# A change to a kernel

A Trainium2 kernel in Tile. Each change is traced through the code before it is run; then its result is given, and at the end why.

## The inputs

From the reference program:

~~~python
D_MODEL = 1024
BATCH = 1
SEQ = 1024
DEPTH = 1
DEC_BATCH = 1
DEC_SEQ = 2048
PAST_LEN = 128
N_META = 16
GRID_W = 64
EPS = 1e-6
NEG = -1e30
NA_HEADS = 8
NA_HEAD_DIM = 64
NA_WIDTH = NA_HEADS * NA_HEAD_DIM
NA_WIN_ROWS = 8
NA_WIN_COLS = 16
NA_QBLOCK = 16
NA_KCOLS = 32
ML_HEADS = 4
ML_HEAD_DIM = 128
ML_WIDTH = ML_HEADS * ML_HEAD_DIM
ML_CHUNK = 64
ML_CONV = 3
SPLITS = (NA_WIDTH, NA_WIDTH, NA_WIDTH, NA_WIDTH, 2 * ML_WIDTH, ML_WIDTH, ML_WIDTH, ML_WIDTH, 4 * ML_HEADS, 2 * D_MODEL)
N_IN = sum(SPLITS)
SPLIT_IDX = tuple(int(s) for s in np.cumsum(SPLITS)[:-1])
GATE_OFF = 4 * NA_WIDTH + 5 * ML_WIDTH
kernel_name = 'hybrid_na_mlstm_encoder'
_drawn_inputs = setup_inputs
def setup_inputs(seed: int = 0) -> dict:
    key = jax.random.key(seed)
    ks = jax.random.split(key, 16)
    f32 = jnp.float32
    nrm = jax.random.normal
    x_prompt = nrm(ks[0], (BATCH, SEQ, D_MODEL), f32)
    x_sample = nrm(ks[1], (DEC_BATCH, DEC_SEQ, D_MODEL), f32)
    meta_tokens = nrm(ks[2], (N_META, D_MODEL), f32)
    g_pre = 1.0 + 0.02 * nrm(ks[3], (DEPTH, D_MODEL), f32)
    w_in = nrm(ks[4], (DEPTH, D_MODEL, N_IN), f32) * (D_MODEL ** -0.5)
    b_in = 0.02 * nrm(ks[5], (DEPTH, N_IN), f32)
    fb = jnp.linspace(3.0, 6.0, ML_HEADS, dtype=f32)
    b_in = b_in.at[:, GATE_OFF + ML_HEADS:GATE_OFF + 2 * ML_HEADS].add(fb)
    b_in = b_in.at[:, GATE_OFF + 3 * ML_HEADS:GATE_OFF + 4 * ML_HEADS].add(fb)
    na_rpb = 0.1 * nrm(ks[6], (DEPTH, NA_HEADS, 2 * NA_WIN_ROWS - 1, 2 * NA_WIN_COLS - 1), f32)
    ml_conv_w = nrm(ks[7], (DEPTH, ML_CONV, 2 * ML_WIDTH), f32) * (ML_CONV ** -0.5)
    ml_head_g = 1.0 + 0.02 * nrm(ks[8], (DEPTH, ML_WIDTH), f32)
    w_a = nrm(ks[9], (DEPTH, NA_WIDTH, D_MODEL), f32) * (NA_WIDTH ** -0.5)
    w_b = nrm(ks[10], (DEPTH, ML_WIDTH, D_MODEL), f32) * (ML_WIDTH ** -0.5)
    w_out = nrm(ks[11], (DEPTH, D_MODEL, D_MODEL), f32) * (D_MODEL ** -0.5)
    g_post = 1.0 + 0.02 * nrm(ks[12], (DEPTH, D_MODEL), f32)
    return {'x_prompt': x_prompt, 'x_sample': x_sample, 'meta_tokens': meta_tokens, 'g_pre': g_pre,
            'w_in': w_in, 'b_in': b_in, 'na_rpb': na_rpb, 'ml_conv_w': ml_conv_w, 'ml_head_g': ml_head_g,
            'w_a': w_a, 'w_b': w_b, 'w_out': w_out, 'g_post': g_post}
def setup_inputs(seed=0):
    import zlib
    import numpy as np
    out = dict(_drawn_inputs(seed))
    spreads = {}
    factors = {'na_rpb': 17.943, 'ml_head_g': 13.156, 'g_post': 12.096}
    for name, (base, spread) in spreads.items():
        noise = np.random.default_rng([zlib.crc32(name.encode()), seed]).standard_normal(out[name].shape)
        drawn = base * np.exp(spread * noise) if base else spread * noise
        out[name] = __import__('jax').numpy.asarray(drawn.astype(out[name].dtype))
    for name, factor in factors.items():
        out[name] = (out[name] * factor).astype(out[name].dtype)
    return out
~~~

## The kernel

This version passes the check below. Parts that the changes do not touch are left out, as marked.

~~~python
from collections import deque
from contextlib import ExitStack
import numpy as np
import concourse.bass as bass
import concourse.tile as tile
from concourse import mybir
F32 = mybir.dt.float32
F32R = mybir.dt.float32r
I32 = mybir.dt.int32
AF = mybir.ActivationFunctionType
ALU = mybir.AluOpType
PSUM = bass.MemoryType.PSUM
DRAM = bass.MemoryType.DRAM
P = 128
TCARGS = dict(schedule_with_timeline_sim=True)
D = 1024
KT = D // P
NM = 16
NIN = 6672
TP, TS = 1024, 2048
SEQLEN = (TP, TS)
EPS = 1e-6
NEG = -(2.0 ** 100)
BIG = 1e30
C_NQ, C_NK, C_NV, C_NZ = 0, 512, 1024, 1536
C_MQ, C_MK, C_MV, C_MZ, C_MO, C_GA, C_GB = 2048, 2560, 3072, 3584, 4096, 4624, 5648
NB_FM = 52
RPB_BASE, RPB_W = 4 * 32 + 16, 15 * 32 + 16
HALF = 528
WU = 264
CB = 2
BL = CB * P
LO_DVE = (0, 1)
BANKS = dict(pj=3, tr=2, sc=1, sm=2)
FIRST = (("S", ((0, 0, (C_NQ, C_NZ, C_GA, C_GA + 512, C_GA + 1024, C_GA + 1536)),
                (1, 0, (C_MQ, C_MK, C_NQ, C_NK, C_NZ)), (1, 1024, (C_MQ, C_MK, C_NQ, C_NK, C_NZ)))),)
PLAN = ((0, 0, "akt"),) + FIRST + ((1, 0, "Gt"), (1, 1024, "Gth"), (1, 0, "h"), ("f", 0, 0), ("f", 0, 1), ("f", 1, 0), ("f", 1, 1), ("f", 1, 2), ("f", 1, 3))
STEPS = (("ml", 0, (), 0.5), ("na", 0, (0, 1), 0.88), ("ml", 1, (), 0.5), ("na", 1, (0, 1, 2, 3), 0.58))
KC0 = (0, 8, 24, 40)
KCN = (24, 32, 32, 24)
OFFC = (15, 7, 7, 7)
S_K = 0.5 * 128 ** -0.5
MAGIC = float(0x5F3759DF)
FM_COLS = [c + P * j for c in (C_NQ, C_NK, C_NZ, C_MQ, C_MK) for j in range(4)] + [C_GA + P * j for j in range(16)]
TM_COLS = [(C_NV, 256), (C_NV + 256, 256), (C_MV, 256), (C_MV + 256, 256), (C_MZ, 256), (C_MZ + 256, 256), (C_MO, WU), (C_MO + WU, WU)]
def _weight_units():
    return ([("i", x, P) for x in FM_COLS] + [("t", *c, a) for c in TM_COLS for a in range(2)]
            + [("m", f, P) for f in range(KT)] + [("o", c, a) for c in range(4) for a in range(2)])
def _row_types(R):
    out = []
    for t in range(R // 8):
        if t == 0:
            out.append((0, 0, 11))
        elif t == R // 8 - 1:
            out.append((2, R - 12, 12))
        else:
            out.append((1, 8 * t - 4, 15))
    return out
def _consts():
    onehot = np.zeros((64, 4, 8, 16), np.float32)
    for cb in range(4):
        for ic in range(16):
            c0 = min(max(cb * 16 + ic - 8, 0), 48)
            onehot[c0, cb, :, ic] = 1.0
    for ir in range(8):
        onehot[49 + ir, :, ir, :] = 1.0
    masks = np.zeros((3, 64, 16, 64), np.float32)
    R = 32
    for typ, tl in ((0, 0), (1, 1), (2, R // 8 - 1)):
        _, lo, n = _row_types(R)[tl]
        slots = list(range(lo, lo + n))
        slots = [None] + slots if typ == 2 else slots + [None]
        for si, row in enumerate(slots):
# ... lines 74 to 80 left out
            for ir in range(8):
                r0 = min(max(tl * 8 + ir - 4, 0), R - 8)
                if row is not None and not r0 <= row < r0 + 8:
                    masks[typ, 49 + ir, si] = NEG
# ... lines 85 to 88 left out
    trimask = np.where(np.stack([le, ge]), 0.0, -BIG).astype(np.float32)
    return dict(
        onehot=onehot.reshape(64, 512),
        masks=masks.reshape(3, 64, 1024),
# ... lines 93 to 96 left out
def _bc(ap, off, n, parts=P):
    return bass.AP(tensor=ap.tensor, offset=ap.offset + off, ap=[[0, parts], [1, n]])
NBW = 4
C512, C256 = 0.235, 0.12
A_NA, A_D, A_A, A_G = 1.1, 1.63, 1.82, 1.3
class K:
    def __init__(self, tc, ins, outs):
        self.tc, self.nc = tc, tc.nc
        self.xs = []
        self.i, self.o = ins, outs
        self.wreq, self.wraw, self.wrdy, self.wout = deque(), deque(), deque(), 0
        self.wseen, self.wkept, self.xkept = set(), {}, {}
        self.rwait = {}
        self.xput, self.turn, self.last, self.turns = deque(), 0, None, False
        self.need = False
        self.bg, self.XF, self.XS, self.sb, self.staged = deque(), {}, {}, {}, deque()
        self.hold, self.early = deque(), True
    def rsqrt8(self, pool, v, shape):
        nc = self.nc
        y = pool.tile(shape, F32, name="nwy", bufs=2)
        t = pool.tile(shape, F32, name="nwt", bufs=2)
        nc.vector.tensor_scalar(y.bitcast(I32), v.bitcast(I32), 1, None, op0=ALU.logical_shift_right)
        nc.vector.tensor_scalar(y.bitcast(I32), y.bitcast(I32), -1.0, MAGIC, op0=ALU.mult, op1=ALU.add)
        for n in range(3):
            nc.vector.scalar_tensor_tensor(t, y, 0.25 ** n, y, op0=ALU.mult, op1=ALU.mult)
            nc.vector.tensor_tensor(t, t, v, op=ALU.mult)
            nc.vector.scalar_tensor_tensor(y, t, 3.0, y, op0=ALU.subtract, op1=ALU.mult)
        return y
    def behind(self, *ins):
        for x in ins:
            self.tc.keep_in_program_order(x)
    def psum(self, tag, shape):
        return self.pp.tile(shape, F32, name=tag, tag=tag, bufs=BANKS[tag])
    def mm3(self, out, ah, al, bh, bl, start=True, stop=True, **more):
        mm = self.nc.tensor.matmul
        mm(out, ah, bh, start=start, stop=False, **more)
        mm(out, ah, bl, start=False, stop=False, **more)
        mm(out, al, bh, start=False, stop=stop, **more)
    def setup(self, ctx):
        tc, nc, i = self.tc, self.nc, self.i
        self.cp = cp = ctx.enter_context(tc.tile_pool(name="cp", bufs=1))
        self.dp = dp = ctx.enter_context(tc.tile_pool(name="dp", bufs=1, space=DRAM))
        self.pp = ctx.enter_context(tc.tile_pool(name="pp", bufs=2, space=PSUM))
        self.ident = cp.tile([P, P], F32, name="ident")
        nc.sync.dma_start(self.ident, i["eye"])
        warm = cp.tile([P, 1], F32, name="warm")
        nc.gpsimd.memset(warm, 0.0)
        nc.scalar.activation(warm, warm, AF.Square)
        self.ones = cp.tile([P, P], F32, name="ones")
# ... lines 146 to 148 left out
        for _ in range(4):
            nc.tensor.matmul(p, self.ones, o, start=True, stop=True)
    def gain(self, name):
        g = self.wp.tile([P, D], F32, name="gain", bufs=1)
        self.nc.sync.dma_start(g, _bc(self.i[name], 0, D))
        return g
    def setup2(self):
        nc, i, cp, dp = self.nc, self.i, self.cp, self.dp
        self.bfm = cp.tile([P, NB_FM], F32, name="bfm")
        nc.sync.dma_start(self.bfm, i["b_fm"])
        self.bfh = cp.tile([P, NB_FM], F32, name="bfh")
        nc.vector.tensor_scalar(self.bfh, self.bfm, 0.5, None, op0=ALU.mult)
        self.cw = cp.tile([P, 24], F32, name="cw")
# ... lines 162 to 164 left out
        self.hg = cp.tile([P, 4], F32, name="hg")
        nc.sync.dma_start(self.hg, i["head_g"])
        nc.vector.tensor_scalar(self.hg, self.hg, -0.125, None, op0=ALU.mult)
        t = lambda n, s: dp.tile(s, F32, name=n)
# ... lines 169 to 185 left out
    def wload(self, most=2):
        while self.wreq and sum(x[1] is not None for x in self.wraw) < most:
            key, src, nk, w = self.wreq.popleft()
            raw = None
            if key[0] == "s":
                raw = self.sload(*key[1:])
            elif key not in self.wseen:
                self.wseen.add(key)
                raw = self.wrp[0].tile([P, 4 * WU], F32, name="wraw", bufs=self.wrp[1])
                self.nc.sync.dma_start(raw[:, :nk * w], src)
            self.wraw.append((key, raw, nk, w))
    def wpump(self, most=NBW, parts=1, copy=None):
        nc, wp = self.nc, self.wp
        self.wload()
        while self.wraw and self.wout < most:
            key, raw, nk, w = self.wraw.popleft()
            n = nk * w
            hi = wp.tile([P, 4 * WU], F32R, name="whi", bufs=NBW)
            lo = wp.tile([P, 4 * WU], F32R, name="wlo", bufs=NBW)
# ... lines 205 to 211 left out
            else:
# ... lines 213 to 220 left out
                for x, part in ((hi, "h"), (lo, "l")):
                    d = self.dp.tile([P, n], F32, name=f"w{part}{len(self.wkept)}")
# ... lines 223 to 229 left out
    def wflush(self, most=99):
        for _ in range(min(most, len(self.hold))):
            d, x = self.hold.popleft()
            self.nc.sync.dma_start(d[:, :], x)
    def wtake(self, n):
        self.wpump()
        return [self.wrdy.popleft() for _ in range(n)]
    def wdone(self, n=1):
        self.wout -= n
        self.wpump()
    def rsum(self, xs, res, first=None):
        nc, wp = self.nc, self.wp
        ss = wp.tile([P, 5], F32, name="ss", bufs=2)
        nc.gpsimd.memset(ss, 1.0)
        todo = list(enumerate(xs))
        if first:
            todo.insert(0, (len(xs), first))
        for q, (xr, n) in todo:
            junk = wp.tile([P, D], mybir.dt.bfloat16, name="xsq", tag="thT", bufs=1)
            nc.scalar.activation(junk[:n], xr[:n], AF.Square, accum_out=ss[:n, q:q + 1])
            yield
        m = len(todo)
        nc.vector.tensor_scalar(ss[:, :m], ss[:, :m], 1.0 / D, EPS, op0=ALU.mult, op1=ALU.add)
        res.append(self.rsqrt8(wp, ss[:, :m], [P, m]))
        yield
    def rdiag(self, r, xr):
        dg = xr[:, :512].rearrange("p (q t) -> p q t", q=4)
        for q in range(4):
            if q % 2:
                self.nc.scalar.activation(dg[:, q], self.ident, AF.Copy, scale=r[:, q:q + 1])
            else:
                self.nc.vector.tensor_scalar(dg[:, q], self.ident, r[:, q:q + 1], None, op0=ALU.mult)
        return dg.rearrange("p q t -> p (q t)")
    def rrows(self, dg, out, tag):
        p = self.psum(tag, [P, 512])
        self.nc.tensor.matmul(p, self.ones, dg, start=True, stop=True)
        self.nc.scalar.activation(out, p, AF.Copy)
    def xparts(self):
        while self.xput:
            self.nc.sync.dma_start(*self.xput.popleft())
        return [self.wp.tile([P, KT, HALF], F32R, name=n, bufs=2) for n in ("xh", "xl")]
    def xsplit(self, x, xt, e, base, gpre):
        nc = self.nc
        for k in (2 * e, 2 * e + 1):
            g, v = gpre[:, k:k + 1], xt[:, k % 2]
            h = x[0][:, k, base:base + v.shape[1]]
            nc.scalar.activation(h, v, AF.Copy, scale=g)
            nc.vector.scalar_tensor_tensor(x[1][:, k, base:base + v.shape[1]], v, g, h.bitcast(F32), op0=ALU.mult, op1=ALU.subtract)
    def tokens(self, s, t0, js, pool, n):
        src = self.i["x_prompt" if s == 0 else "x_sample"]
        out = []
        for j in js:
            xr = pool.tile([P, D], F32, name="xr", bufs=n)
            self.nc.sync.dma_start(xr, src[t0 + P * j:t0 + P * (j + 1), :])
            out.append((xr, P))
        return out
    def xtload(self, s, t0, e, pool, n):
        xt = pool.tile([P, 2, 512], F32, name="xt", tag="xr", bufs=n)
        self.nc.sync.dma_start(xt, self.i["xt"][2 * s + t0 // 512, e].rearrange("p (k t) -> p k t", k=2))
        return xt
    def opening(self, xp):
        nc, wp, cp = self.nc, self.wp, self.cp
        self.gpre = cp.tile([P, KT], F32, name="gpre")
        nc.sync.dma_start(self.gpre, self.i["g_pre"])
        nc.vector.tensor_scalar(self.gpre, self.gpre, -0.125, None, op0=ALU.mult)
        xm = cp.tile([P, KT, NM], F32, name="xm")
# ... lines 296 to 300 left out
        mt = xp.tile([P, D], F32, name="xr", bufs=9)
# ... lines 302 to 323 left out
        for _ in self.rsum(toks, res, (mt, NM)):
            pass
        self.rc = cp.tile([P, 9], F32, name="rc")
        self.rr = wp.tile([P, 2, 512], F32, name="rr", tag="gain", bufs=1)
        self.rm = cp.tile([P, NM], F32, name="rm")
        dt = wp.tile([P, HALF], F32, name="dt", tag="thT", bufs=1)
# ... lines 330 to 335 left out
        def rows():
            self.rrows(dg, self.rr[:, 0], "sm")
            p = self.psum("sm", [P, 512])
            nc.tensor.matmul(p[:, :NM], self.ones[:NM], dm, start=True, stop=True)
            nc.scalar.activation(self.rm, p[:, :NM], AF.Copy)
        self.rwait[0, 0] = rows
    def build_half(self, s, t0, res):
        nc, wp = self.nc, self.wp
        if (s, t0) in self.xkept:
# ... lines 345 to 347 left out
            for name, part in zip(("xh", "xl"), self.xkept[s, t0]):
                x.append(wp.tile([P, KT, HALF], F32R, name=name, bufs=2))
# ... lines 350 to 352 left out
            res.append(tuple(x))
            return
        if (s, t0) in self.XF:
            xts = [self.xfload(self.XF[s, t0], e) for e in range(4)]
# ... lines 357 to 365 left out
            self.xkeep(s, t0, x)
            return
        if s == 0:
            xts = self.xnext or [self.xtload(s, t0, e, wp, 4) for e in range(4)]
# ... lines 370 to 375 left out
            if not self.done:
                p = self.psum("sm", [P, 512])
                nc.tensor.matmul(p[:, :KT], self.ident, g, start=True, stop=True)
                g = self.cp.tile([P, KT], F32, name="gx")
# ... lines 380 to 392 left out
            def rows():
                self.rrows(dg, self.rr[:, 1], "sm")
                self.xp.close()
            self.rwait[s, t0] = rows
        else:
# ... lines 398 to 403 left out
            rr = wp.tile([P, 512], F32, name="rx", tag="thT", bufs=1)
# ... lines 405 to 421 left out
    def xkeep(self, s, t0, x):
        where = [j for j, g in enumerate(PLAN) if g[:2] == (s, t0 // 1024 * 1024)]
        self.XF.pop((s, t0), None)
        if where[-1] - where[0] >= len(where):
            self.xkept[s, t0] = []
            for x, part in zip(x, "hl"):
                d = self.dp.tile([P, KT, 512], F32, name=f"x{part}{s}_{t0}")
                self.xput.extend((d[:, k, :], x[:, k, :512].bitcast(F32)) for k in range(KT))
                self.xkept[s, t0].append(d)
    def beside(self):
        self.turn += 1
        if self.bg and self.turn % 2 == 0:
            if next(self.bg[0], "end") == "end":
                self.bg.popleft()
        if self.xput and self.turn % 2:
            self.nc.sync.dma_start(*self.xput.popleft())
    def fm_evac(self, col, s, t0, meta, chunks, ps):
# ... lines 439 to 441 left out
        st = wp.tile([P, HALF], F32, name="st", bufs=4)
        m = NM if meta else 0
        n = 512 + m
        for (c0, c1), p in zip(chunks, ps):
# ... lines 446 to 454 left out
            elif C_NZ <= col < C_MQ:
                zb = wp.tile([P, HALF], F32, name="st", bufs=4)
# ... lines 457 to 476 left out
        if meta and C_NK <= col < C_NV:
            km = wp.tile([P, 64], F32, name="km", bufs=1)
# ... lines 479 to 482 left out
    def fm_half(self, col, w, x, s, t0, meta, done=None, tags=None, late=None):
# ... lines 484 to 489 left out
        ps = [self.psum(next(tags), [P, 512]) for _ in chunks] if tags else []
        nq = len(chunks)
        step = 2 if nq == 1 else 4
        order = [(q, k) for q in range(nq) for k in range(KT)] if tags is None else [(q, k) for k in range(KT) for q in range(nq)]
        for j, (q, k) in enumerate(order):
            c0, c1 = chunks[q]
            if q == len(ps):
                ps.append(self.psum("pj", [P, 512]))
            self.mm3(ps[q][:, :c1 - c0], w[0][:, k, :], w[1][:, k, :], x[0][:, k, c0:c1], x[1][:, k, c0:c1],
                     start=k == 0, stop=k == KT - 1)
            if j == len(order) - 1:
                if done:
                    done()
# ... lines 503 to 509 left out
    def tm_unit(self, col, halves, wd):
        nc, wp = self.nc, self.wp
        ws = self.wtake(2)
        bb = wp.tile([P, WU], F32, name="bb", bufs=2)
        nc.sync.dma_start(bb[:, :wd], _bc(self.i["b_in"], col, wd))
        todo = []
        for x, s, t0, meta in halves:
            base = NM if meta else 0
            todo += [(x, s, base + 2 * P * j, P, 2, t0 + 2 * P * j) for j in range(2)]
            if meta and not (C_MZ <= col < C_GA - wd):
                todo.append((x, s, 0, NM, 1, None))
        for j, (x, s, c, n, cnt, tok) in enumerate(todo):
            st = wp.tile([P, 2, WU], F32, name="stT", bufs=4)
            for a in range(cnt):
# ... lines 524 to 526 left out
                for k in range(KT):
# ... lines 528 to 532 left out
                    if k == 3:
                        if j == len(todo) - 1 and a == cnt - 1:
                            self.wdone()
                        yield 12 * C256
                if j == len(todo) - 1 and a == cnt - 1:
                    self.wdone()
                if s == 0:
# ... lines 540 to 546 left out
    def tm_store(self, col, wd, s, n, cnt, tok, st):
        nc, wp = self.nc, self.wp
        def rows(d, c0, c1, lo):
            return d[lo:lo + n * cnt, c0:c1].rearrange("(a p) c -> p a c", p=n)
        f = col % 512
        if C_MZ <= col < C_MO:
            th = wp.tile([P, 2, WU], F32, name="thT", bufs=1)
# ... lines 554 to 556 left out
        elif col >= C_MO:
            c0 = col - C_MO
            no = min(wd, 512 - c0)
            if wd > no:
                g = wd - no
# ... lines 562 to 585 left out
    def prebuild(self, s, t0):
        nc, wp, dp = self.nc, self.wp, self.dp
        rr = self.rr
        if s:
            rr = wp.tile([P, 2, 512], F32, name="rr", tag="gain", bufs=1)
# ... lines 591 to 599 left out
        for c in range(2):
            self.XF[s, t0 + 512 * c] = dp.tile([P, KT, 512], F32, name=f"xf{s}_{t0 + 512 * c}")
        xf = [self.XF[s, t0 + 512 * c] for c in range(2)]
        xs = self.XS[s, t0] = [dp.tile([P, 4, 512], F32, name=f"xs{s}_{t0}_{j}") for j in range(4)]
        for e in range(2):
# ... lines 605 to 616 left out
            s1 = self.s0.tile([P, 2, 512], F32, name="s1", bufs=1)
# ... lines 618 to 629 left out
    def xfload(self, d, e):
        xt = self.wp.tile([P, 2, 512], F32, name="xt", tag="xr", bufs=4)
        self.nc.sync.dma_start(xt, d[:, 2 * e:2 * e + 2, :])
        return xt
    SORDER = (1, 6, 5, 2, 7, 4, 3)
    def sstage(self, s, t0, u):
        a1, a2 = self.XF[s, t0], self.XF[s, t0 + 512]
        s1, s2, s3, s4 = self.XS[s, t0]
        d, e = {1: (a1, 0), 2: (a1, 2), 3: (s4, 0), 4: (a2, 2), 5: (s1, 0), 6: (s2, 0), 7: (s3, 0)}[u]
        self.staged.append([self.xfload(d, e), self.xfload(d, e + 1)])
    def sfactor(self, u):
        nc = self.nc
        xh, xl = self.sf[u]
        for j, x in enumerate(self.staged.popleft()):
            h = xh[:, 2 * j:2 * j + 2]
            self.behind(nc.scalar.activation(h, x, AF.Copy))
            self.behind(nc.vector.tensor_tensor(xl[:, 2 * j:2 * j + 2], x, h.bitcast(F32), op=ALU.subtract))
    def sbegin(self, s, t0):
# ... lines 648 to 653 left out
        r = [self.s0.tile([P, KT, 512], F32R, name=n) for n in ("r0h", "r0l")]
        q = [self.s0.tile([P, 4, 512], F32R, name=n) for n in ("r1h", "r1l")]
# ... lines 656 to 664 left out
    def sorder(self, visits):
        n = sum(len(v[2]) for v in visits)
        out = [(0, u) for u in (1, 6, 5, 2, 7)]
        for m in range(1, n):
            out += [(m, 1), (m - 1, 4), (m - 1, 3), (m, 6), (m, 5), (m, 2), (m, 7)]
        return out + [(n - 1, 4), (n - 1, 3)]
    def sload(self, n, u):
        c = self.sdq[n][2]
        u0 = self.unit["i", c, P]
        b = self.sb.setdefault(n, {})
        def get(i, j, pool, name, tag, bufs):
            x = pool.tile([P, 4 * WU], F32, name=name, tag=tag, bufs=bufs) if tag == "wraw" else pool.tile([P, 2 * 512], F32, name=name, tag=tag, bufs=bufs)
            x = x[:, :1024].rearrange("p (a c) -> p a c", a=2)
            for a in range(2):
                self.nc.sync.dma_start(x[:, a], self.i["wu"][u0 + j + 2 * a, :, 512 * i:512 * i + 512])
            b[i, j] = x
# ... lines 681 to 685 left out
        elif u == 2:
            get(1, 0, self.s0, "b21", "b21", 1)
        return True
    def ssum(self, n, u):
        b, sub = self.sb[n], lambda *x: self.behind(self.nc.vector.tensor_tensor(*x, op=ALU.subtract))
        if u == 6:
            sub(b[0, 0], b[0, 1], b[0, 0])
            b["t"] = self.s0.tile([P, 2, 512], F32, name="t2", bufs=1)
            sub(b["t"], b[1, 1], b[0, 0])
        elif u == 7:
            sub(b[0, 1], b[1, 1], b[0, 1])
        elif u == 4:
            sub(b["t"], b[1, 0], b["t"])
        return {1: b[0, 0], 6: b.get("t"), 5: b[0, 0], 2: b.get((1, 0)), 7: b[0, 1], 4: b.get("t"), 3: b.get((1, 1))}[u]
    def scol(self, col):
        bi = (col // P) if col < 4608 else 36 + (col - 4624) // P
        return self.bfm[:, bi:bi + 1]
    def sout(self, col, s, t, st):
        if C_MQ <= col < C_MV:
            dst, lo = (self.MQ if col < C_MK else self.MK)[s][(col % 512) // P], NM + t
        elif col >= C_GA:
            dst, lo = self.GT[s][(col - C_GA) // P], t
        else:
            dst, lo = (self.NQ, self.NK, None, self.NZ)[col // 512][s][(col % 512) // P], t
        self.nc.sync.dma_start(dst[:, lo:lo + 512], st[:, :512])
    def ssnap(self, p, col):
        x = self.wp.tile([P, 2, WU], F32, name="sn", tag="stT", bufs=4).rearrange("p a c -> p (a c)")[:, :512]
        self.nc.scalar.activation(x, p, AF.Identity, bias=self.scol(col))
        return x
    def sadd(self, p, x, col, s, t):
        nc = self.nc
        st = self.wp.tile([P, HALF], F32, name="st", bufs=4)
        o = st[:, :512]
        if col < C_NK:
            v = lambda y: y.rearrange("p (r b c) -> p r b c", r=8, b=4)
            nc.vector.tensor_tensor(o.rearrange("p (b r c) -> p r b c", r=8, b=4), v(p), v(x), op=ALU.add)
        else:
            nc.vector.tensor_tensor(o, p, x, op=ALU.add)
        if C_NZ <= col < C_MQ:
            th = self.wp.tile([P, HALF], F32, name="st", bufs=4)[:, :512]
            nc.scalar.activation(th, o, AF.Tanh, scale=0.5)
            nc.vector.scalar_tensor_tensor(o, th, 1.0, o, op0=ALU.add, op1=ALU.mult)
        elif col >= C_GA:
            nc.scalar.activation(o, o, AF.Tanh, scale=0.5)
        self.sout(col, s, t, st)
    def sdirect(self, p, col, s, t):
        nc = self.nc
        st = self.wp.tile([P, HALF], F32, name="st", bufs=4)
# ... lines 734 to 736 left out
        b = self.scol(col)
        if col < C_NK:
            nc.scalar.activation(o.rearrange("p (b r c) -> p r b c", r=8, b=4), p.rearrange("p (r b c) -> p r b c", r=8, b=4),
                                 AF.Identity, bias=b)
        elif C_NZ <= col < C_MQ:
            th = self.wp.tile([P, HALF], F32, name="st", bufs=4)[:, :512]
            nc.scalar.activation(th, p, AF.Tanh, bias=bh, scale=0.5)
            nc.scalar.activation(o, p, AF.Identity, bias=b)
            nc.vector.scalar_tensor_tensor(o, th, 1.0, o, op0=ALU.add, op1=ALU.mult)
        elif col >= C_GA:
            nc.scalar.activation(o, p, AF.Tanh, bias=bh, scale=0.5)
        else:
# ... lines 749 to 751 left out
        s, t0, c, _ = self.sdq[n]
# ... lines 753 to 770 left out
    def sstream(self, visits, nxt):
        nc = self.nc
        x = [self.wp.tile([P, KT, HALF], F32R, name=n, bufs=2) for n in ("xh", "xl")]
# ... lines 774 to 776 left out
        self.sq = {}
        ends = [j == len(self.sdq) - 1 or self.sdq[j + 1][3] != self.sdq[j][3] for j in range(len(self.sdq))]
        after = None
        seen = 0
        for n, u in self.sorder(visits):
            s, t0, c, v = self.sdq[n]
            if u == 1:
                q = self.sq[n] = dict(done=set())
                for a in range(2):
                    q["C", a] = self.psum(("pj", "pj", "pj", "sc")[(2 * n + a) % 4], [P, 512])
                if n == 0 and len(visits) > 1:
                    self.bg.append(self.prebuild(*visits[1][:2]))
                if ends[n]:
                    while self.bg:
                        if next(self.bg[0], "end") == "end":
                            self.bg.popleft()
                    if v + 1 < len(visits):
                        for w in (1, 6):
                            self.sstage(*visits[v + 1][:2], w)
# ... lines 796 to 813 left out
            if ends[n]:
                if v + 1 < len(visits):
                    if u == 3 and v + 2 < len(visits):
                        self.bg.append(self.prebuild(*visits[v + 2][:2]))
                    vs, vt = visits[v + 1][:2]
# ... lines 819 to 825 left out
        for _ in after:
# ... lines 827 to 829 left out
    def layout(self, cols):
        tiles = lambda *x: [c + P * j for c in x for j in range(4)]
        fm = dict(a=tiles(C_MQ, C_MK), k=tiles(C_NK), q=tiles(C_NQ), z=tiles(C_NZ), G=tiles(C_GA, C_GA + 512), h=tiles(C_GA + 1024, C_GA + 1536), t=[])
        tm = dict(t=[(C_MO, WU), (C_MO + WU, WU)] + [(c, 256) for c in (C_MV, C_MV + 256, C_MZ, C_MZ + 256, C_NV, C_NV + 256)])
        f, t = sum((fm[c] for c in cols), []), sum((tm.get(c, []) for c in cols), [])
        jobs = [("fm", f[j:j + 4]) for j in range(0, len(f), 4)]
        return jobs[:1] + [("tm", c) for c in t] + jobs[1:]
    def requests(self):
        self.unit = unit = {k: j for j, k in enumerate(_weight_units())}
        for item in PLAN:
            if item[0] == "S":
                for n, u in self.sorder(item[1]):
                    self.wreq.append((("s", n, u), None, KT, P))
                continue
            s, t0, cols = item
            if s == "f":
                keys = [("m", f, P) for f in range(KT)] + [("o", c, a) for c in range(4) for a in range(2)]
            else:
                keys = []
                for kind, c in self.layout(cols):
                    keys += [("i", x, P) for x in c] if kind == "fm" else [("t", *c, a) for a in range(2)]
            for k in keys:
                nk, w = (KT, P) if k[0] in "im" else (4, k[2] if k[0] == "t" else 256)
                self.wreq.append((k, self.i["wu"][unit[k], :, :nk * w], nk, w))
    def spread(self, gen, chunks, until=None):
        steps = 22 if until is None else 12
        def side(last=False):
            nonlocal acc, over
            acc += steps / chunks
            while not over and (acc >= 1.0 or last):
                acc -= 1.0
                x = next(gen, "end")
                over = x == "end" or (until is not None and x == until)
                if x == "wait":
                    break
        acc, over = 0.0, False
        return side
    def group(self, s, t0, meta, cols, reuse, nxt):
        todo = [(s, t0, meta), (s, t0 + 512, False)]
        jobs = self.layout(cols)
        nb = None
        for j, (kind, c) in enumerate(jobs):
            if j == 1 and s == 0:
                self.sx = ExitStack()
                self.s0 = self.sx.enter_context(self.tc.tile_pool(name="s0", bufs=1, side="right", reuse_waits="tile"))
                self.bg.append(self.prebuild(0, 0))
            if kind == "tm":
                for cost in self.tm_unit(c[0], [(x,) + h for x, h in zip(self.xs, todo)], c[1]):
                    yield cost
                    self.beside()
                if s and jobs[j + 1][0] != "tm":
                    self.done |= {(c, s, t0) for c in "mn"}
                continue
            ws = self.wtake(len(c))
            last = j == len(jobs) - 1
            for hf in range(2):
                side = None
# ... lines 887 to 930 left out
    def twice(self, out, d, r0, c0):
        for a in (0, 64):
            self.nc.sync.dma_start(out[a:a + 64], d[r0:r0 + 64, c0:c0 + out.shape[1]])
    def na(self, s, rts):
        tc, nc, i = self.tc, self.nc, self.i
        rows = _row_types(SEQLEN[s] // 64)
        with tc.tile_pool(name=f"na{s}{rts[0]}", bufs=1, side="right", reuse_waits="tile") as np_:
            self.qB = [np_.tile([P, 4, P], F32R, name=f"qB{j}") for j in range(2)]
            self.kx = [np_.tile([P, 16, 64], F32R, name=f"kx{j}") for j in range(2)]
            self.gts = [np_.tile([P, 17, 48], F32, name=f"gt{j}") for j in range(2)]
# ... lines 941 to 945 left out
            heads = [(rt, pr, hh) for rt in rts for pr in range(4) for hh in range(2)]
            n = len(heads)
            prep = self.na_prep(np_, s, rows, heads, 0)
            for k in range(6):
# ... lines 950 to 955 left out
            ready = {}
            for u in range(len(units) + 3):
                if u < len(units):
                    j, cb = units[u]
                    if cb == 0:
# ... lines 961 to 967 left out
                yield A_NA
                if u < len(units):
                    self.na_scale(np_, ready[u])
                    if cb:
                        next(prep, None)
                yield A_NA
                if 2 <= u <= len(units) + 1:
                    self.na_turn(np_, ready[u - 2], rows)
                    if u < len(units) and cb >= 2:
                        next(prep, None)
                yield A_NA
# ... lines 979 to 981 left out
    def na_bias(self, rows, heads, j):
        rt, pr, hh = heads[j]
        typ, _, nr = rows[rt]
        g0 = (5, 1, 0)[typ]
        a, b = max(g0, 1), min(g0 + nr + 1, 16)
        self.nc.sync.dma_start(self.gts[j % 2][:, a:b, :], self.i["rpb"][2 * pr + hh, :, a - 1:b - 1, :])
    def na_prep(self, np_, s, rows, heads, j):
# ... lines 989 to 993 left out
        qr = np_.tile([P, 512], F32, name="qr", bufs=1)
        stk = np_.tile([P, 4, P], F32R, name="stk", bufs=2)
# ... lines 996 to 998 left out
        kr = np_.tile([P, 16, 64], F32, name="kr", bufs=1)
        kd = np_.tile([P, 16, 64], F32R, name="kd", bufs=2)
# ... lines 1001 to 1004 left out
        if hh == 0:
            self.vr = np_.tile([P, 8, P], F32, name="vr", bufs=1)
# ... lines 1007 to 1010 left out
            self.zt = np_.tile([P, 512], F32, name="zt", bufs=2)
            nc.sync.dma_start(self.zt, self.NZ[s][pr][:, rt * 512:(rt + 1) * 512])
            self.yg = np_.tile([P, 512], F32, name="yg", bufs=2)
# ... lines 1014 to 1025 left out
        vt = np_.tile([P, 8, 2, 64], F32R, name="vt", bufs=2)
# ... lines 1027 to 1032 left out
    def na_scores(self, np_, unit, rows):
# ... lines 1034 to 1036 left out
        typ, _, nr = rows[rt]
# ... lines 1038 to 1045 left out
        pr_ = np_.tile([P, 512], F32, name="prb", bufs=3)
        mx = np_.tile([P, 1], F32, name="mx", bufs=4)
        nc.vector.tensor_tensor_reduce(
            out=so, in0=so, in1=gt[:, g0:g0 + ns, c0:c0 + kn],
            op0=ALU.add, op1=ALU.min, scale=-1.0, scalar=3.0e38, accum_out=mx)
        sm = np_.tile([P, 1], F32, name="sm", bufs=4)
        nc.scalar.activation(pr_[:, :N].rearrange("p (b a c) -> p b a c", b=nb, c=8),
# ... lines 1053 to 1055 left out
    def na_scale(self, np_, unit):
        nc = self.nc
        pr_, sm, N, _ = unit[3]
        nc.vector.reciprocal(sm, sm)
        nc.vector.tensor_scalar(pr_[:, :N], pr_[:, :N], sm, None, op0=ALU.mult)
    def na_turn(self, np_, unit, rows):
        nc = self.nc
        pr_, _, N, nb = unit[3]
        ks = N // nb
        pt = self.psum("tr", [P, 4, P])
        for ch in range(nb):
            nc.tensor.transpose(pt[:ks, ch, :], pr_[:, ch * ks:(ch + 1) * ks], self.ident)
        pts = np_.tile([P, 4, 2, P], F32R, name="pts", bufs=2)
        nc.scalar.activation(pts[:ks, :nb, 0, :], pt[:ks, :nb], AF.Copy)
        nc.vector.tensor_tensor(pts[:ks, :nb, 1, :], pt[:ks, :nb], pts[:ks, :nb, 0, :].bitcast(F32), op=ALU.subtract)
        unit[4] = pts
    def na_out(self, np_, unit, s):
        nc = self.nc
        (stk, qb, kd, vt, yg, zt), (rt, pr, hh), cb, (_, _, N, nb), pts = unit[:5]
# ... lines 1075 to 1084 left out
        if hh and cb == 3:
            nc.vector.tensor_tensor(yg, yg, zt, op=ALU.mult)
            nc.sync.dma_start(self.YA[s][rt][pr][:, :], yg)
            self.done.add(("na", s, rt, pr))
    def ml_gates(self, s, keep, mp, res):
        nc = self.nc
        T = SEQLEN[s]
        NC_ = 1 + T // P
        NR = 4 * NC_
        t = lambda n, sh, dt=F32, bufs=1: mp.tile(sh, dt, name=n, bufs=bufs)
        kt = lambda n: keep.tile([P, NC_, 4], F32, name=n, bufs=1)
# ... lines 1096 to 1107 left out
        for d in range(2):
            nc.scalar.activation(e[:, d], gv[:, d, 1], AF.Abs)
            nc.vector.tensor_scalar(lf[:, d], gv[:, d, 1], 0.0, None, op0=ALU.min)
        nc.scalar.activation(fl(e), fl(e), AF.Exp, scale=-1.0)
        ln = t("g_ln", [P, 2, NC_, 4])
# ... lines 1113 to 1122 left out
        def one(d):
# ... lines 1124 to 1138 left out
            rv = (lambda x: x) if d == 0 else (lambda x: x[:, ::-1])
            nc.vector.tensor_tensor_scan(out=rv(cm), data0=rv(aR), data1=rv(aR), initial=-3.0e38, op0=ALU.max, op1=ALU.max)
            end = P - 1 if d == 0 else 0
            pg = self.psum("sm", [P, 512])
# ... lines 1143 to 1154 left out
            for h in range(4):
                w = slice(h, NR, 4)
                nc.vector.tensor_tensor_scan(out=rv(me[:, w]), data0=rv(rg[:, w]), data1=rv(ra[:, w]), initial=0.0,
                                             op0=ALU.add, op1=ALU.max)
            if d == 0:
                nc.vector.tensor_copy(mpv[:, 4:], me[:, :NR - 4])
# ... lines 1161 to 1167 left out
            uR = t("g_uR", [NR, P], bufs=2)
            nc.vector.tensor_scalar(uR, cm, mpc, -1.0, op0=ALU.max, op1=ALU.mult)
            nc.sync.dma_start(self.UD[s][d][:, :], uR)
            uend = t("g_ue", [NR, 1], bufs=2)
# ... lines 1172 to 1203 left out
    def conv_load(self, mp, src, c0, n, T):
        nc = self.nc
        L = NM + T
        raw = mp.tile([P, BL + 2], F32, name="raw", bufs=3)
        a, b = max(c0 - 1, 0), min(c0 + n + 1, L)
        if a > c0 - 1:
            nc.gpsimd.memset(raw[:, 0:1], 0.0)
        if b < c0 + n + 1:
            nc.gpsimd.memset(raw[:, n + 1:n + 2], 0.0)
        nc.sync.dma_start(raw[:, a - c0 + 1:b - c0 + 1], src[:, a:b])
        return raw
    def conv(self, mp, raw, h, is_k, n):
        nc = self.nc
        w0 = (12 if is_k else 0) + 3 * h
        w = [self.cw[:, w0 + j:w0 + j + 1] for j in range(3)]
        c = mp.tile([P, BL], F32, name="cv", bufs=1)
        nc.scalar.activation(c[:, :n], raw[:, 0:n], AF.Copy, scale=w[0])
        yield
        for j in (1, 2):
            nc.vector.scalar_tensor_tensor(c[:, :n], raw[:, j:j + n], w[j], c[:, :n], op0=ALU.mult, op1=ALU.add)
        th = mp.tile([P, BL], F32, name="th", bufs=1)
        nc.scalar.activation(th[:, :n], c[:, :n], AF.Tanh, scale=0.5 / (S_K if is_k else 0.5))
        yield th, c
    def ml(self, s):
        tc, nc = self.tc, self.nc
        T = SEQLEN[s]
        NB = T // BL
        with tc.tile_pool(name=f"mg{s}", bufs=1, side="right", reuse_waits="tile") as keep:
            with tc.tile_pool(name=f"mt{s}", bufs=1, side="right", reuse_waits="tile") as mp:
                self.tri = keep.tile([P, 2, P], F32, name="tri")
                nc.sync.dma_start(self.tri, self.i["tri"])
                self.trim = keep.tile([P, 2, CB, P], F32, name="trim")
# ... lines 1236 to 1239 left out
            with tc.tile_pool(name=f"ml{s}", bufs=1, side="right", reuse_waits="tile") as mp:
                self.vas = [mp.tile([P, CB, 130], F32, name=f"va{j}") for j in range(3)]
# ... lines 1242 to 1245 left out
                def step():
                    for x in tuple(norms):
                        if next(x, "end") == "end":
                            norms.remove(x)
# ... lines 1250 to 1262 left out
    def vload(self, mp, s, h, tok, np_, nch):
        nc = self.nc
        va = self.vas[0]
        self.vas = self.vas[1:] + [va]
        nc.sync.dma_start(va[:np_, :nch, 0:P],
                          self.MV[s][tok:tok + np_ * nch, h * P:(h + 1) * P].rearrange("(c p) f -> p c f", p=np_))
        return va
    def ml_states(self, mp, s, h, g, NB, sts):
        nc = self.nc
        seq = [(BL, NM + b * BL) for b in range(NB - 1, -1, -1)] + [(NM, 0)]
        N = len(seq)
        raws, vas, convs, kfs, vws = {}, {}, {}, {}, {}
        def load(i):
            if i < N:
                n, c0 = seq[i]
                raws[i] = self.conv_load(mp, self.MK[s][h], c0, n, SEQLEN[s])
                vas[i] = self.vload(mp, s, h, c0, min(n, P), max(1, n // P))
        def conv_a(i):
            if i < N:
                convs[i] = self.conv(mp, raws.pop(i), h, True, seq[i][0])
                next(convs[i])
        def conv_b(i):
            if i < N:
                n, c0 = seq[i]
                th, c = next(convs.pop(i))
                kf = mp.tile([P, BL], F32, name="kf", bufs=3)
                nc.vector.scalar_tensor_tensor(kf[:, :n], th[:, :n], 1.0, c[:, :n], op0=ALU.add, op1=ALU.mult)
                if c0:
                    nc.sync.dma_start(self.KF[s][h][:, c0 - NM:c0 - NM + n], kf[:, :n])
                kfs[i] = kf
        def vsplit(i):
            if i < N:
# ... lines 1295 to 1297 left out
                vwh = mp.tile([P, CB, 2, 130], F32R, name="vwh", tag="bh", bufs=2)
                vwl = mp.tile([P, CB, 2, 130], F32R, name="vwl", tag="bl", bufs=2)
# ... lines 1300 to 1315 left out
        for i in range(N):
# ... lines 1317 to 1323 left out
            kth = mp.tile([P, CB, P], F32R, name="kth", tag="kh", bufs=2)
            ktl = mp.tile([P, CB, P], F32R, name="ktl", tag="kl", bufs=2)
# ... lines 1326 to 1340 left out
            if b == NB - 1:
                sts[b] = mp.tile([P, CB, 260], F32, name="st", bufs=NB)
                nc.gpsimd.memset(sts[b][:, CB - 1, 130:260], 0.0)
            if b:
                sts[b - 1] = mp.tile([P, CB, 260], F32, name="st", bufs=NB)
# ... lines 1346 to 1356 left out
    def ml_outputs(self, mp, s, h, g, NB, sts, norms):
# ... lines 1358 to 1360 left out
        def load(b):
            if b < NB:
                t0 = b * BL
                raws[b] = self.conv_load(mp, self.MQ[s][h], NM + t0, BL, SEQLEN[s])
                kfs[b] = kf = mp.tile([P, BL], F32, name="kf", bufs=3)
# ... lines 1366 to 1368 left out
                for d in range(2):
                    um = mp.tile([P, CB, P], F32, name="um", bufs=4)
# ... lines 1371 to 1374 left out
        def gates(b):
            if b % 2:
                tzs[b // 2] = [mp.tile([P, 4, P], F32, name=n, tag="tz", bufs=2) for n in ("tog", "szg")]
                for x, d in zip(tzs[b // 2], (self.TO, self.SZ)):
                    nc.sync.dma_start(x, d[s][(b - 1) * BL:(b + 1) * BL, h * P:(h + 1) * P].rearrange("(c p) f -> p c f", p=P))
        def conv_a(b):
            if b < NB:
                convs[b] = self.conv(mp, raws.pop(b), h, False, BL)
                next(convs[b])
        def conv_b(b):
            if b < NB:
                convs[b] = next(convs[b])
        def conv_c(b):
            if b < NB:
                th, c = convs.pop(b)
                nc.vector.scalar_tensor_tensor(c, th, 1.0, c, op0=ALU.add, op1=ALU.mult)
                qx = mp.tile([P, CB, 2, P], F32R, name="qx", bufs=2)
                cv = c.rearrange("p (j t) -> p j t", j=CB)
                nc.scalar.activation(qx[:, :, 0], cv, AF.Copy)
                nc.vector.tensor_tensor(qx[:, :, 1], cv, qx[:, :, 0].bitcast(F32), op=ALU.subtract)
                qs[b] = qx
        def kv(b):
            if b < NB:
                kf = kfs.pop(b)
                kh = mp.tile([P, CB, P], F32R, name="kh", tag="kh", bufs=2)
                kl = mp.tile([P, CB, P], F32R, name="kl", tag="kl", bufs=2)
                nc.scalar.activation(f2(kh), kf, AF.Copy)
                nc.vector.tensor_tensor(f2(kl), kf, f2(kh).bitcast(F32), op=ALU.subtract)
                kss[b] = kh, kl
        def decay(b, d):
            if b < NB:
                um = ums[b][d]
                nc.vector.tensor_tensor(um, um, self.trim[:, d], op=ALU.add)
                for j in range(CB):
                    nc.scalar.activation(um[:, j], um[:, j], AF.Exp, bias=g[d]["a"][:, 1 + b * CB + j, h:h + 1])
        def state(b):
            if b < NB:
                va = vas.pop(b)
                vh = mp.tile([P, CB, 130], F32R, name="vh", bufs=1)
                vl = mp.tile([P, CB, 130], F32R, name="vl", bufs=1)
# ... lines 1415 to 1423 left out
                cch = mp.tile([P, CB, 260], F32R, name="cch", bufs=1)
                ccl = mp.tile([P, CB, 260], F32R, name="ccl", bufs=1)
# ... lines 1426 to 1428 left out
        def scores(b):
            (kh, kl), qx = kss.pop(b), qs[b]
            s0 = self.psum("sc", [P, CB, 2, P])
            for j in range(CB):
                nc.tensor.matmul(s0[:, j].rearrange("p a t -> p (a t)"), kh[:, j, :], qx[:, j].rearrange("p a t -> p (a t)"),
                                 start=True, stop=False)
                nc.tensor.matmul(s0[:, j, 0], kl[:, j, :], qx[:, j, 0], start=False, stop=True)
            ss = mp.tile([P, CB, P], F32, name="ss", bufs=1)
            nc.scalar.activation(ss, s0[:, :, 1], AF.Copy)
            nc.vector.tensor_tensor(ss, ss, s0[:, :, 0], op=ALU.add)
            shs[b] = ss
        def weigh(b):
            ss = shs[b]
            sh = mp.tile([P, 2, CB, P], F32R, name="sh", tag="bh", bufs=2)
            sl = mp.tile([P, 2, CB, P], F32R, name="sl", tag="bl", bufs=2)
            for d in range(2):
                um = ums[b][d]
                nc.vector.tensor_tensor(um, um, ss, op=ALU.mult)
                nc.scalar.activation(sh[:, d], um, AF.Copy)
                nc.vector.tensor_tensor(sl[:, d], um, sh[:, d].bitcast(F32), op=ALU.subtract)
            shs[b] = sh, sl
        def back(b, j):
# ... lines 1451 to 1456 left out
            if j == 0:
                nums[b] = mp.tile([P, CB, 2, 130], F32, name="num", bufs=1)
# ... lines 1459 to 1466 left out
        def finish(b):
# ... lines 1468 to 1470 left out
            den = mp.tile([P, CB, 2], F32, name="den", bufs=2)
# ... lines 1472 to 1476 left out
            if not a:
                hbs[q] = mp.tile([P, 2 * CB, P], F32, name="hb", bufs=2)
# ... lines 1479 to 1527 left out
    def ml_norm(self, mp, s, h, q, hb, tz):
# ... lines 1529 to 1531 left out
        bs = mp.tile([P, 4, 6], F32, name="bs", bufs=1)
        mv = mp.tile([P, 4, 2], F32, name="mv", bufs=1)
# ... lines 1534 to 1544 left out
        for _ in range(12):
# ... lines 1546 to 1551 left out
    def yload(self, s, b):
        nc, fp, n = self.nc, self.wp, 512
        yh = fp.tile([P, KT, n], F32R, name="yh", tag="xh", bufs=2)
        yl = fp.tile([P, KT, n], F32R, name="yl", tag="xl", bufs=2)
# ... lines 1556 to 1558 left out
        def load(k):
            nc.sync.dma_start(yl[:, k].bitcast(F32), self.YA[s][b][k][:, :] if k < 4 else self.YB[s][k - 4][:, b * n:(b + 1) * n])
            todo.append((k, step + 7))
        def low(k):
            nc.vector.tensor_tensor(yl[:, k], yl[:, k].bitcast(F32), yh[:, k].bitcast(F32), op=ALU.subtract)
            self.yk.add(k)
# ... lines 1565 to 1580 left out
    def ystart(self, s, b):
        self.ygen = self.yload(s, b)
        return self.ygen
    def final(self, s, b, nxt):
# ... lines 1585 to 1589 left out
        _, yh, yl = self.y
        mh = fp.tile([P, KT, n], F32R, name="mh", tag="xh", bufs=2)
        ml = fp.tile([P, KT, n], F32R, name="mlo", tag="xl", bufs=2)
        tgs = {}
        def gates(ft):
            if ft < KT:
                tgs[ft] = []
                for br in (1, 0):
                    tg = fp.tile([P, n], F32, name="tg", tag=("st", "stT")[br], bufs=4)
                    nc.sync.dma_start(tg, self.GT[s][8 * br + ft][:, t0:t0 + n])
                    tgs[ft].insert(0, tg)
# ... lines 1601 to 1631 left out
        yt = [fp.tile([P, D], F32, name="yo", tag="xr", bufs=4) for _ in range(4)]
        ssq = fp.tile([P, 4, 4], F32, name="ssq", bufs=2)
        sqj = fp.tile([P, 256], mybir.dt.bfloat16, name="sqj", tag="thT", bufs=1)
# ... lines 1635 to 1638 left out
        if not nxt:
            self.last = []
            for tt in range(4):
                x = [fp.tile([P, 512], F32, name="xres", tag="st", bufs=4) for _ in range(2)] if tt < 2 else \
                    fp.tile([P, 4 * WU], F32, name="xres", tag="wraw", bufs=2)[:, :D].rearrange("p (a c) -> p a c", a=2)
# ... lines 1644 to 1647 left out
        def prods(p, tt, ws, k0, k1):
            o = p[:, :256]
            xs = slice(tt * P, tt * P + P)
            for k in range(k0, k1):
                wh, wl = ws[k // 4][0][:, k % 4, :], ws[k // 4][1][:, k % 4, :]
                nc.tensor.matmul(o, mh[:, k, xs], wh, start=k == 0, stop=False)
                nc.tensor.matmul(o, mh[:, k, xs], wl, start=False, stop=False)
                nc.tensor.matmul(o, ml[:, k, xs], wh, start=False, stop=k == KT - 1)
# ... lines 1656 to 1704 left out
    def final_out(self, s, t0, yt, ssq, a, b):
# ... lines 1706 to 1708 left out
        def load(tt):
            if tt < b:
                xr.append(fp.tile([P, 4 * WU], F32, name="xres", tag="wraw", bufs=2)[:, :D])
                nc.sync.dma_start(xr[-1], src[t0 + tt * P:t0 + tt * P + P, :])
# ... lines 1713 to 1716 left out
        sv = fp.tile([P, 4], F32, name="sv", bufs=2)
# ... lines 1718 to 1733 left out
    def dense(self, ctx):
        tc, nc = self.tc, self.nc
        self.wp = ctx.enter_context(tc.tile_pool(name="wp", bufs=1, reuse_waits="tile"))
# ... lines 1737 to 1739 left out
        xp = self.xp.enter_context(tc.tile_pool(name="xp", bufs=1, side="right", reuse_waits="tile"))
# ... lines 1741 to 1744 left out
        for j, item in enumerate(PLAN):
# ... lines 1746 to 1762 left out
            if not self.done:
                z = self.wp.tile([P, 64], F32, name="km", bufs=1)
# ... lines 1765 to 1798 left out
def build(tc, ins, outs):
    engines = {mybir.EngineType.PE}
    with ExitStack() as ctx, tc.manual_schedule(engines=engines):
        K(tc, ins, outs).run(ctx)
# ... lines 1803 to 1836 left out
def kernel(**inputs):
    import concourse.bacc as bacc
    from concourse.bass_utils import run_bass_kernel_spmd
    nc = bacc.Bacc("TRN2", target_bir_lowering=False, num_devices=1, dynamic_dma_scratch_size=2048)
    arrays = _layout(inputs)
    ins = {k: nc.dram_tensor(k, v.shape, mybir.dt.from_np(v.dtype), kind="ExternalInput").ap() for k, v in arrays.items()}
    outs = [nc.dram_tensor(f"out{j}", (n, D), F32, kind="ExternalOutput").ap() for j, n in enumerate((TP, TS))]
    with tile.TileContext(nc, **TCARGS) as tc:
        build(tc, ins, outs)
    r = run_bass_kernel_spmd(nc, [arrays], core_ids=[0])
    got = r.results[0]
    return got["out0"].reshape(1, TP, D), got["out1"].reshape(1, TS, D)
~~~

## The check

Each version is built for the chip and then run in the instruction-level simulator with its race detector on. The run must end, and the outputs must be finite and agree with the reference within bounds. A version can fail by a data race, a semaphore race, a deadlock, NaN or inf, wrong values, a read of memory that it has not written, or a refusal by the build. The simulator fills memory that was never written with NaN and refuses most reads of bytes that still belong to an earlier tile. Tile gives a tile its slot at its first write; tiles of one tag take their slots in the order in which the code first writes them, while other ready work may be reordered; a deadlock over slots is found when the kernel is built.

## Change 1, to the kernel above

~~~diff
--- before.py
+++ after.py
@@ -33,9 +33,9 @@
 LO_DVE = (0, 1)
 BANKS = dict(pj=3, tr=2, sc=1, sm=2)
 FIRST = (("S", ((0, 0, (C_NQ, C_NZ, C_GA, C_GA + 512, C_GA + 1024, C_GA + 1536)),
-                (1, 0, (C_MQ, C_MK, C_NQ, C_NK, C_NZ)), (1, 1024, (C_MQ, C_MK, C_NQ, C_NK, C_NZ)))),)
-PLAN = ((0, 0, "akt"),) + FIRST + ((1, 0, "Gt"), (1, 1024, "Gth"), (1, 0, "h"), ("f", 0, 0), ("f", 0, 1), ("f", 1, 0), ("f", 1, 1), ("f", 1, 2), ("f", 1, 3))
-STEPS = (("ml", 0, (), 0.5), ("na", 0, (0, 1), 0.88), ("ml", 1, (), 0.5), ("na", 1, (0, 1, 2, 3), 0.58))
+                (1, 0, (C_MQ, C_MK, C_NQ, C_NK, C_NZ)))),)
+PLAN = ((0, 0, "akt"),) + FIRST + ((1, 0, "Gt"), (1, 1024, "akqztGh"), (1, 0, "h"), ("f", 0, 0), ("f", 0, 1), ("f", 1, 0), ("f", 1, 1), ("f", 1, 2), ("f", 1, 3))
+STEPS = (("ml", 0, (), 0.5), ("na", 0, (0, 1), 0.92), ("ml", 1, (), 0.61), ("na", 1, (0, 1, 2, 3), 0.74))
 KC0 = (0, 8, 24, 40)
 KCN = (24, 32, 32, 24)
 OFFC = (15, 7, 7, 7)
~~~

### Trace

1. Diff in order.
   - `FIRST` loses the visit `(1, 1024, (C_MQ, C_MK, C_NQ, C_NK, C_NZ))`, so `sstream` runs two visits.
   - `PLAN` item `(1, 1024, "Gth")` becomes `(1, 1024, "akqztGh")`. This touches the DRAM tiles MQ, MK, NQ, NK and NZ of sequence 1, and the weight queue.
   - `STEPS` changes three ratios: 0.88 to 0.92, 0.5 to 0.61 and 0.58 to 0.74. No buffer is touched.

2. `sorder`: visits of 6 and 5 column groups give n = 11. The list starts (0,1),(0,6),(0,5),(0,2),(0,7), adds seven entries for each m in 1..10, and ends (10,4),(10,3). That makes 77 = 7*11 units. `requests` and `sstream` call the same function, so the weight queue stays aligned. At `ends[n]` of the last group, `v + 1 < len(visits)` is 1 + 1 < 2, which is false, so nothing is staged for a third visit. `prebuild(*visits[1][:2])` still runs for (1, 0). This part is consistent.

3. Is `XF[1, 1024]` still made? Only `prebuild` fills it, for `visits[1]` or `visits[v + 2]`. With v = 0, `v + 2 < 2` is false. `build_half(1, 1024)` therefore leaves the `XF` branch and, since s is 1, takes the `else` branch with `rx` on tag `thT`. Its 512 floats fit inside the 528 of `[P, 2, WU]`. Most of that branch is left out, so it settles nothing. The tag's size and count do not grow.

4. `xkeep`: for (1, 1024), `where` = [3], and 0 >= 1 is false, so nothing is kept or needed. For (1, 0), `where` = [2, 4], and 2 >= 2 keeps the halves, as before.

5. Weights: the MQ, MK and NK keys `("i", x, P)` were first loaded by `(0, 0, "akt")`. In the new group `key not in self.wseen` is false for them, so `raw` is None and the copy must come from `wkept`. The keys `("t", ...)` already use this route. The condition for keeping a copy is in left-out lines of `wpump`. The NQ and NZ columns are first seen as "i" keys here and load `wu` directly. `requests` and `group` share `layout`, so their order agrees.

6. `layout("akqztGh")`: f holds 8+4+4+4+8+8 = 36 columns, which is nine jobs. The return is `jobs[:1] + [("tm", c) for c in t] + jobs[1:]`:
   - job 0: MQ
   - jobs 1 to 8: tm
   - job 9: MK
   - job 10: NK
   - job 11: NQ
   - job 12: NZ
   - jobs 13 to 16: G and h

7. When is sequence 1 declared ready? In the tm arm: `if s and jobs[j + 1][0] != "tm": self.done |= {(c, s, t0) for c in "mn"}`. At j = 8, `jobs[9]` is fm and s = 1, so ("m",1,1024) and ("n",1,1024) enter `done`. Before the change, MQ, MK, NQ, NK and NZ of this half had been written by the third S visit, so the tm results were the last missing piece. Now only MQ and the tm outputs exist at that point. The MK, NK, NQ and NZ columns for tokens 1024 to 2047 come in jobs 9 to 12.

8. Who reads first? `ml_states` for s = 1 has NB = 2048/256 = 8, and its sequence begins at b = 7 with c0 = 16 + 1792 = 1808. `conv_load(mp, self.MK[s][h], c0, n, ...)` reads columns 1807 to 2063. These lie in the half that job 9 has not yet written. Dependencies follow code order, so a load emitted before the store does not wait for it; the later store becomes the one that waits. The DMA reads never-written DRAM.

9. Does pace hide this? ml 0 and na 0 run first. na 0 has 2*8*4 = 64 units. Removing the S visit takes away about 20*48*0.235*7/8 = 197 of dense work before the ready mark. Job 9 is 4*48*0.235 = 45 long. The consumer of `done` (`run`, `sparse`) is left out, so whether ml 1 is already waiting at the mark is not certain. If it is, the read at step 8 comes first.

10. `fm_evac` prints an arm for `C_NZ <= col < C_MQ`. NQ's block-ordered layout would be in left-out lines. `BANKS` stays at 3+2+1+2 = 8, and no pool grows in the printed lines.

11. Weighing: the strongest fault is the ready mark after tm, set ahead of the MK, NK, NQ and NZ stores of (1, 1024). It would appear as a read of unwritten DRAM, with NaN as its consequence. Doubt remains over the unseen step driver and the unseen `else` branch. The forecast is a failure by an unwritten read.

Verdict before the run: it reads memory that it has not written, or goes out of bounds (chance of passing: 36 in 100).

### Result

The version produced NaN or inf.

~~~text
NonfiniteError: mk10_199 has 32896 nan elements, 100%
~~~

## Trying a fix

Steps 7 and 8 of the trace found this fault. In `mk10_199`, `mk10` is likely `MK[1][0]`, and 32896 is 128 * 257: the partitions times columns 1807 to 2063, which `conv_load` reads at c0 = 1808. All of them are NaN, so job 9 had not stored them yet.

~~~diff
--- before.py
+++ after.py
@@ -870,4 +870,6 @@
         nb = None
         for j, (kind, c) in enumerate(jobs):
+            if s and "t" in cols and all(a == "fm" and b[0] >= C_GA for a, b in jobs[j:]):
+                self.done |= {(a, s, t0) for a in "mn"}
             if j == 1 and s == 0:
                 self.sx = ExitStack()
@@ -878,6 +880,4 @@
                     yield cost
                     self.beside()
-                if s and jobs[j + 1][0] != "tm":
-                    self.done |= {(c, s, t0) for c in "mn"}
                 continue
             ws = self.wtake(len(c))
~~~

Both marks of (1, 1024) now come at job 13, when only gate columns remain, so the MK, NK, NQ and NZ jobs have been traced. MK is three jobs old by then, which covers a store likely deferred past its job. For `Gt` the mark stays at job 9, directly after tm. The remaining risks are the unseen step driver, which must now wait longer, and the unseen evacuation of NQ, which this plan newly uses for sequence 1. Chance of passing: 66 in 100.

The patched version passed the check.

The pass confirms that holding the mark back until only gate columns remain removes the early load; the patched version was not run on a chip. The patch cures the fault and keeps the whole change. It orders more than "m" needs: "m" now also waits for the NK, NQ and NZ jobs, which the mLSTM does not read. `MK[1][0]` and the deferred store were guesses at left-out lines, marked likely.

## Why change 1 failed

The rule comes from Tile, which draws dependencies in the order in which the code emits the accesses: a load emitted before its store gets whatever the DRAM held. In the passing kernel the mark after the tm jobs was safe, because the removed visit had already written MQ, MK, NQ, NK and NZ of this half. A chip would presumably compute from leftover bytes (inferred, not run).

The trace in hindsight. The forecast was right about the fault: the unwritten read of steps 7 and 8, which decided the case, showed itself as NaN. The recount agrees: 77 units, 36 columns in nine jobs, about 197 and 45 for the costs, and 8 banks. The result settles the doubt of step 9: the mLSTM load was emitted before the MK stores. Steps 3, 5 and 10 rested on left-out lines of `build_half`, `wpump` and `fm_evac`; the patched version still runs the same groups and passes, so those routes hold.

To carry over. When work moves from one phase of a plan into another, find the line that marks its results ready and list which buffers are written before that mark in the new job order.
